# A change to a kernel

A Trainium2 kernel in raw Bass. Each change is traced through the code before it is run; then its result is given, and at the end why.

## The inputs

From the reference program:

~~~python
D_MODEL = 1024
BATCH = 1
SEQ = 256
DEPTH = 2
M_HEADS = 4
M_QK_DIM = 128
M_V_DIM = 256
M_QK_WIDTH = M_HEADS * M_QK_DIM
M_V_WIDTH = M_HEADS * M_V_DIM
M_CHUNK = 64
CONV_K = 4
A_Q_HEADS = 16
A_KV_HEADS = 4
A_HEAD_DIM = 64
A_GROUP = A_Q_HEADS // A_KV_HEADS
A_Q_WIDTH = A_Q_HEADS * A_HEAD_DIM
A_KV_WIDTH = A_KV_HEADS * A_HEAD_DIM
WINDOW = 128
N_BUCKETS = 32
MAX_DISTANCE = 128
D_FF = 4 * D_MODEL
EPS = 1e-6
IN_SIZES = (2 * M_QK_WIDTH, M_V_WIDTH, M_V_WIDTH, M_HEADS, M_HEADS,
            A_Q_WIDTH, A_KV_WIDTH, A_KV_WIDTH, D_MODEL, D_MODEL)
N_IN = sum(IN_SIZES)
DEPTH_2 = 1
HEAD_DIM = 64
N_HEADS_MOBA = 8
N_HEADS_SB = 8
W_MOBA = N_HEADS_MOBA * HEAD_DIM
W_SB = N_HEADS_SB * HEAD_DIM
MOBA_BLOCK = 256
MOBA_TOPK = 3
Q_CHUNK = 128
PEER_HEADS = 8
PEER_NKEYS = 128
PEER_N_EXPERTS = PEER_NKEYS * PEER_NKEYS
PEER_QDIM = 256
PEER_HALF = PEER_QDIM // 2
PEER_TOPK = 16
PEER_TOK_CHUNK = 128
RMS_EPS = 1e-6
IN_WIDTH = sum(IN_SPLITS)
_drawn_inputs = setup_inputs
def setup_inputs(seed=0):
    out = dict(first_inputs(seed))
    for name, value in second_inputs(seed + 1).items():
        if name != "x":
            out[name + "_2"] = value
    return out
def setup_inputs(seed=0):
    import zlib
    import numpy as np
    out = dict(_drawn_inputs(seed))
    spreads = {}
    factors = {'conv_b': 3.53,
     'b_igate': 64.0,
     'attn_sinks': 3.911,
     'norm1_g_2': 3.935,
     'norm2_g_2': 17.102,
     'final_norm_g_2': 27.971}
    for name, (base, spread) in spreads.items():
        noise = np.random.default_rng([zlib.crc32(name.encode()), seed]).standard_normal(out[name].shape)
        drawn = base * np.exp(spread * noise) if base else spread * noise
        out[name] = __import__('jax').numpy.asarray(drawn.astype(out[name].dtype))
    for name, factor in factors.items():
        out[name] = (out[name] * factor).astype(out[name].dtype)
    return out
~~~

## The kernel

This version passes the check below. Parts that the changes do not touch are left out, as marked.

~~~python
from contextlib import ExitStack, contextmanager
import numpy as np
import concourse.bass as bass
from concourse import mybir
F32 = mybir.dt.float32
F32R = mybir.dt.float32r
U32 = mybir.dt.uint32
I32 = mybir.dt.int32
ALU = mybir.AluOpType
ACT = mybir.ActivationFunctionType
X = mybir.AxisListType.X
P = 128
D, SEQ, DEPTH = 1024, 256, 2
TT = SEQ // P
KT = D // P
# ... lines 16 to 18 left out
M_HEADS, M_DK, M_DV = 4, 128, 256
# ... lines 20 to 28 left out
P_HEADS, P_KEYS, P_TOP = 8, 128, 16
HP = 2 * P_HEADS
SLOTS = P_HEADS * P_TOP
N_EXPERTS = P_KEYS * P_KEYS
RING = 3
RAW_RING = 3
UNIT = 2048
GATE_F = 64
ALL_HEADS = TT * P_HEADS
ITEMS = TT * SLOTS
# ... lines 39 to 42 left out
def route_after(g):
    first = {1: 3, 2: 14, 3: 24}.get(g, P_TOP * (g - 2) + 4)
# ... lines 45 to 47 left out
def ring_places():
    places = []
    for n in range(ITEMS):
        last = {p: m for m, p in enumerate(places)}
        places.append(min((p for p in range(PLACES) if OPEN_FROM[p] <= n), key=lambda p: (last.get(p, -1), p)))
    return places
PLACE = ring_places()
USER_BEFORE = [max((m for m in range(n) if PLACE[m] == PLACE[n]), default=None) for n in range(ITEMS)]
USES_BEFORE = [PLACE[:n].count(PLACE[n]) for n in range(ITEMS)]
SIGNALS = {
# ... lines 58 to 63 stand in the diff
    "hn_ready": "a tile is normed", "turned": "a tile of features is transposed, in PSUM",
    "x_hi": "its rounded part is made", "x_lo": "and the rest of it",
    "gate_loaded": "the gates' weights are here", "gate_hi": "their rounded part", "gate_lo": "and the rest",
    "gate_done": "their product", "gate_in": "with its bias", "gate_nabs": "minus |forget gate|", "gate_exp": "its exp",
    "gate_ln": "log(1 + exp)", "gate_row": "a step of the running sums", "gate_m": "the last one: -(B + M)",
    "gate_enm": "exp(-(B + M))", "columns_done": "a, -M and exp(-m) stand on columns, in PSUM", "acol_ready": "and in memory",
    "pads_ready": "ones beside the values, zeros before the first token", "conv_tap": "a tap of the convolution",
    "conv": "its last tap", "silu_sig": "the sigmoid of it", "silu": "its silu", "z_ready": "a - M of a head",
# ... lines 72 to 85 left out
    "g_loaded": "a norm's weights are here", "x_fin": "the first block's output", "x_gain": "half a tile ahead of its norm, times the norm's weights",
# ... lines 87 to 194 left out
SLOT = [g % RING for g in range(QUERY0 + 2)] + [(QUERY0 + h % 2) % RING for h in range(2, P_HEADS)]
USER = [max((v for v in range(g) if SLOT[v] == SLOT[g]), default=None) for g in range(len(SLOT))]
HOME = [g % RING for g in range(QUERY0 + 5)] + [RAW_RING + i for i in range(3)]
LAST_AT_HOME = [max((v for v in range(g) if HOME[v] == HOME[g]), default=None) for g in range(len(HOME))]
class Counts:
# ... lines 200 to 204 left out
    def mark(self, name, key=0, by=1):
        assert (name, self.scope, key) not in self.where, (name, key)
        self.total[name] = self.total.get(name, 0) + by
        self.where[name, self.scope, key] = self.total[name]
        return by
    def at(self, name, key=0, scope=None):
        return self.known.where[name, self.scope if scope is None else scope, key] if self.known else 1
    @contextmanager
    def within(self, scope):
        outer, self.scope = self.scope, scope
        yield
        self.scope = outer
    def unit(self, u):
        return DEPTH * NU + u if self.scope == "second" else self.scope * NU + u
def build(nc, A, out, known):
    counts = Counts(known)
    ctx = ExitStack()
    at, mark = counts.at, counts.mark
    S = {name: ctx.enter_context(nc.semaphore(name)) for name in SIGNALS}
    with ctx:
# ... lines 225 to 230 left out
        xa_hi, xa_lo, xb_hi, xb_lo = xa[:, 0], xa[:, 1], xb[:, 0], xb[:, 1]
        w_hi, w_lo = sb("w_hi", [P, RING, UNIT], F32R), sb("w_lo", [P, RING, UNIT], F32R)
# ... lines 233 to 235 left out
        x_res = sb("x_res", [P, TT, D])
        ident = sb("ident", [P, P])
# ... lines 238 to 253 left out
        raw = [view(f"raw{s}", s * UNIT, UNIT) for s in range(RAW_RING)]
# ... lines 255 to 279 left out
        gb = view("gb", o, KT * SEQ).rearrange("p (k t) -> p k t", k=KT)
        sm = view("sm", o, 2 * 384).rearrange("p (b c) -> p b c", b=2)
        o += KT * SEQ
        aq = view("aq", o, KT * SEQ).rearrange("p (k t) -> p k t", k=KT)
# ... lines 284 to 290 left out
        att_banks = ctx.enter_context(nc.psum_tensor("att", [P, 4, 512], F32))
        att = [att_banks[:, b, :] for b in range(4)]
        units, units2 = layer_units(), second_units()
# ... lines 294 to 312 left out
        g_mlp, g_next = area("mo", 0, D), area("mo", D, D)
# ... lines 314 to 354 left out
        def unit_dma(sp, u):
            g = counts.unit(u)
            src = A["units2"][u * P:(u + 1) * P, :] if counts.scope == "second" else A["units"][counts.scope, u * P:(u + 1) * P, :]
            if LAST_AT_HOME[g] is not None:
                sp.wait_ge(S["lo_ready"], LAST_AT_HOME[g] + 1)
            s = HOME[g]
            sp.dma_start(raw[s], src).then_inc(S[f"w_loaded{s}"], mark(f"w_loaded{s}", u, 16))
        def sync_program(sp):
# ... lines 363 to 370 stand in the diff
                for u, unit in enumerate(units):
                    if unit == ("mqk", 2, "F"):
                        if l > 0:
                            sp.wait_ge(S["gate_lo"], at("gate_lo", 0, l - 1))
                        sp.dma_start(gate_raw[:], A["gates"][l].rearrange("p (k n) -> p k n", k=KT)).then_inc(
                            S["gate_loaded"], mark("gate_loaded", 0, 16))
                    elif unit == ("aq", 0, "F") and l == 0:
                        sp.dma_start(bias, A["bias"].rearrange("p (h c) -> p h c", h=A_HEADS)).then_inc(
                            S["bias_loaded"], mark("bias_loaded", 0, 16))
                    elif unit == ("wo", 0, "T"):
                        sp.wait_ge(S["turned"], at("turned", ("hm", KT - 1)))
                        sp.dma_start(g_mlp, rows_of(A["norm_mlp_g"][l:l + 1, :])).then_inc(S["g_loaded"], mark("g_loaded", "mlp", 16))
                        after = A["norm_mix_g"][l + 1:l + 2, :] if l + 1 < DEPTH else A["norm1_g_2"]
                        sp.dma_start(g_next, rows_of(after)).then_inc(S["g_loaded"], mark("g_loaded", "next", 16))
                    elif unit == ("up", 2, "F") and l == DEPTH - 1:
# ... lines 386 to 392 stand in the diff
                    sp.wait_ge(S["pair_done"], at("pair_done", STEPS[-1]))
                    sp.dma_start(g_peer, rows_of(A["norm2_g_2"])).then_inc(S["g_loaded"], mark("g_loaded", "n2", 16))
                    sp.dma_start(g_last, rows_of(A["final_norm_g_2"].rearrange("(o d) -> o d", o=1))).then_inc(
                        S["g_last_loaded"], mark("g_last_loaded", 0, 16))
                    sp.wait_ge(S["x_lo"], at("x_lo", ("y2", KT - 1)))
                    for h in range(HP):
                        sp.dma_start(raw_keys[:, h, :], A["peer_sub_keys_2"][0, h // 2, h % 2]).then_inc(
# ... lines 400 to 402 left out
            for h in (0, 1, 2, 5, 6, 7, 3, 4):
                if h == 5:
                    sp.wait_ge(S["pair_mx"], at("pair_mx", (PAIRS - 1, 1, 1)))
                elif h == 7:
                    sp.wait_ge(S["y_ready"], at("y_ready", 3))
                unit_dma(sp, at_unit2["pq", h])
            sp.wait_ge(S["final_ready"], at("final_ready"))
            sp.dma_start(out[0, 0:P, :], x_res[:, 0, :]).then_inc(S["out_stored"], 16)
            sp.wait_ge(S["half_ready"], at("half_ready"))
            sp.dma_start(out[0, P:2 * P, 0:512], x_res[:, 1, 0:512]).then_inc(S["out_stored"], 16)
            sp.wait_ge(S["out_stored"], 48)
        def split_hi(act, u):
            g = counts.unit(u)
            s = SLOT[g]
            if USER[g] is not None:
                act.wait_ge(S["unit_done"], USER[g] + 1)
            act.wait_ge(S[f"w_loaded{HOME[g]}"], at(f"w_loaded{HOME[g]}", u))
            nc.scalar.copy(w_hi[:, s, :], raw[HOME[g]]).then_inc(S["hi_ready"], 1)
        def split_lo(dve, u):
            g = counts.unit(u)
# ... lines 423 to 428 stand in the diff
            pool.wait_ge(S["hi_ready"], g + 1)
            pool.wait_ge(S["lo_ready"], g)
            nc.gpsimd.tensor_tensor(w_lo[:, s, :], raw[HOME[g]], w_hi[:, s, :].bitcast(F32), ALU.subtract).then_inc(S["lo_ready"], 1)
        def passes(out_, lh, ll, rh, rl, first, last):
            nc.tensor.matmul(out_, lh, rh, start=first, stop=False)
            nc.tensor.matmul(out_, ll, rh, start=False, stop=False)
            return nc.tensor.matmul(out_, lh, rl, start=False, stop=last)
        def unit_f(banks, s, xh, xl, key, turned=None, between=lambda: None):
# ... lines 437 to 446 left out
        def unit_wide(banks, s, x2, key, between=lambda: None):
# ... lines 448 to 456 left out
        def unit_y(banks, s, xh, xl, key, turned=None):
# ... lines 458 to 467 left out
        def unit_v(banks, s, xh, xl, key):
            h, lw = whi(s, "F"), wlo(s, "F")
            for t in range(TT):
                for k in range(8):
                    tok = slice(t * P, (t + 1) * P)
                    m = passes(banks[0][:, t * 256:(t + 1) * 256], xh[:, k, tok], xl[:, k, tok],
                               h[:, k, :], lw[:, k, :], k == 0, k == 7)
            m.then_inc(S["unit_done"], mark("unit_done", key))
        def half_t(banks, s, xh, xl, t, k0, first, last, ks=range(4)):
            h, lw = whi(s, "T"), wlo(s, "T")
            tok = slice(t * P, (t + 1) * P)
            for k in ks:
# ... lines 480 to 492 stand in the diff
                    if t == 0:
                        m.then_inc(S["tile_done"], mark("tile_done", (tag, n_)))
                    else:
                        m.then_inc(S["unit_done"], mark("unit_done", ("u", u)))
        def unit_t(banks, s, xh, xl, k0, first, last, key, between=lambda: None):
            for t in range(TT):
                if t == 1:
                    between()
                m = half_t(banks, s, xh, xl, t, k0, first, last)
            m.then_inc(S["unit_done"], mark("unit_done", key))
        ssq, rstd = small[:, 0:2], small[:, 2:4]
        gain_ssq, fin_ms, fin_eps, fin_rstd = (small[:, 124 + 2 * i:126 + 2 * i] for i in range(4))
        eps_d, eps_v, idle, zero_all, idle_dve = small[:, 240:242], small[:, 242:250], small[:, 251:252], small[:, 252:253], small[:, 253:254]
        junk = hn
        def norm_act(act, tag, t):
            if tag == "mix" and counts.scope == 0:
                act.wait_ge(S["x_loaded"], at("x_loaded", t, "start"))
            elif tag == "mix":
                act.wait_ge(S["mlp_added"], at("mlp_added", (1, t), counts.scope - 1))
            elif tag == "last":
                act.wait_ge(S["x_peer"], at("x_peer", (t, 1)))
            else:
                act.wait_ge(S["emptied_dve"], at("emptied_dve", ("wo" if tag == "mlp" else "mix", 2 + t)))
            nc.scalar.activation(junk[:, t, :], x_res[:, t, :], ACT.Square, scale=D ** -0.5, accum_out=ssq[:, t:t + 1]).then_inc(
                S["ssq_ready"], mark("ssq_ready", (tag, t)))
# ... lines 518 to 524 left out
        def norm_dve(dve, tag, t, g):
            dve.wait_ge(S["rstd_ready"], at("rstd_ready", (tag, t)))
            for b in range(2):
                half = slice(512 * b, 512 * b + 512)
                nc.vector.scalar_tensor_tensor(hn[:, t, half], x_res[:, t, half], rstd[:, t:t + 1], g[:, half], ALU.mult, ALU.mult).then_inc(
                    S["hn_ready"], mark("hn_ready", (tag, t, b)))
        def tile_pe(pe, tag, t):
            for k in range(KT):
                if k % 4 == 0:
                    pe.wait_ge(S["hn_ready"], at("hn_ready", (tag, t, k // 4)))
                m = nc.tensor.transpose(att[2 * t + k // 4][:, (k % 4) * P:(k % 4 + 1) * P], hn[:, t, k * P:(k + 1) * P], ident[:])
                if k % 4 == 3:
                    m.then_inc(S["turned"], mark("turned", (tag, t, k // 4)))
        def tile_act(act, dst_hi, tag, t):
            for b in range(2):
                act.wait_ge(S["turned"], at("turned", (tag, t, b)))
                nc.scalar.copy(dst_hi[:, 4 * b:4 * b + 4, t * P:(t + 1) * P], att[2 * t + b][:].rearrange("p (k n) -> p k n", k=4)).then_inc(
                    S["x_hi"], mark("x_hi", (tag, t, b)))
        def tile_dve(dve, dst_hi, dst_lo, tag, t, halves=range(2)):
            for b in halves:
                dve.wait_ge(S["x_hi"], at("x_hi", (tag, t, b)))
                nc.vector.tensor_tensor(dst_lo[:, 4 * b:4 * b + 4, t * P:(t + 1) * P], att[2 * t + b][:].rearrange("p (k n) -> p k n", k=4),
                                        dst_hi[:, 4 * b:4 * b + 4, t * P:(t + 1) * P].bitcast(F32), ALU.subtract).then_inc(
                    S["x_lo"], mark("x_lo", (tag, t, b)))
# ... lines 549 to 561 left out
        def turn_dve(dve, dst_hi, dst_lo, tag, scale, kts=KT):
            for k in range(kts):
                dve.wait_ge(S["x_hi"], at("x_hi", (tag, k | 1)))
                ps = att[k // 2][:, (k % 2) * SEQ:(k % 2 + 1) * SEQ]
                nc.vector.scalar_tensor_tensor(dst_lo[:, k, :], ps, scale(k), dst_hi[:, k, :].bitcast(F32),
                                                   ALU.mult, ALU.subtract).then_inc(S["x_lo"], mark("x_lo", (tag, k)))
        g_i, g_f, g_n, g_e = gates[:, 0, :], gates[:, 1, :], gates[:, 2, :], gates[:, 3, :]
        g_B, g_a, g_M, g_m = gates[:, 4, :], gates[:, 5, :], gates[:, 6, :], gates[:, 7, :]
# ... lines 570 to 603 left out
        TURNED_WITHIN = {("mo", 3): 0, ("ga", 1): 1, ("ga", 3): 2, ("gb", 1): 3}
        SCORED_UNITS = {at_unit[after]: j for after, j in SCORED_AFTER.items()}
        SPLIT_EARLY = {at_unit[after] + 3 for after in SCORED_AFTER}
        def emptied(eng, name, i):
            eng.wait_ge(S["emptied_act" if name in BY_ACT else "emptied_dve"], at("emptied_act" if name in BY_ACT else "emptied_dve", (name, i)))
        def layer_pe(pe, l):
# ... lines 610 to 616 stand in the diff
                        pe.wait_ge(S["y_lo"], at("y_lo", 2 * i + 1))
                    if name == "down" and i % 2 == 0:
                        pe.wait_ge(S["ff_lo"], at("ff_lo", i + 1))
                xh, xl = (xb_hi, xb_lo) if name in ("bm", "wo", "down") else (xa_hi, xa_lo)
                return BANKS[name, i], SLOT[counts.unit(u)], xh, xl
# ... lines 622 to 629 left out
            def gate_products():
                pe.wait_ge(S["gate_lo"], at("gate_lo"))
                for k in range(KT):
                    m = passes(att[0][0:GW, 0:SEQ], gate_hi[:, k, :], gate_lo[:, k, :], xa_hi[:, k, :], xa_lo[:, k, :],
                               k == 0, k == KT - 1)
                m.then_inc(S["gate_done"], mark("gate_done"))
# ... lines 636 to 643 stand in the diff
                        m = nc.tensor.matmul(att[2][:, (2 * n_ + t) * 4:(2 * n_ + t) * 4 + 4], row[:, t * P:(t + 1) * P],
                                             ident[0:4, 0:4], start=True, stop=True)
                m.then_inc(S["columns_done"], mark("columns_done"))
            def kq(h):
# ... lines 648 to 686 left out
            def turn_probs(j):
                for c in range(3):
                    if c < 2:
                        pe.wait_ge(S["probs_scaled"], at("probs_scaled", (j, c)))
                    for g in range(GROUP):
                        m = nc.tensor.transpose(att[c][:, g * P:(g + 1) * P], lg[:, g, c * P:(c + 1) * P], ident[:])
                    m.then_inc(S["probs_turned"], mark("probs_turned", (j, c)))
# ... lines 694 to 704 left out
            def turn_hm():
                pe.wait_ge(S["ha_ready"], at("ha_ready", A_KV - 1))
                turn_pe(pe, lambda k, t: mo[:, t, k * P:(k + 1) * P], "hm", [("hm_ready", (0, 3)), ("hm_ready", (1, 3))])
            def early_tile(later):
                with counts.within(later):
                    tile_pe(pe, "mix", 0)
            if l == 0:
                tile_pe(pe, "mix", 0)
            for u, (name, i, kind) in enumerate(units):
                if (name, i) in (("mv", 1), ("wo", 3), ("up", 1), ("down", 15)):
# ... lines 715 to 721 stand in the diff
                    by_tile(pe, step, u, (0, 4), (True, False), (False, True), "up", lambda t: tile_pe(pe, "mlp", 1) if t == 0 else None, "mlp")
                elif (name, i) == ("down", 14):
                    by_tile(pe, step, u, (4, 4), (False, False), (True, True), "down",
                            lambda t: early_tile(l + 1) if t == 1 and l + 1 < DEPTH else None)
# ... lines 726 to 732 stand in the diff
                        unit_f(b, s, xh, xl, ("u", u), {("bm", 0): "hm", ("ba", 0): "ha"}.get((name, i)), between)
                    elif kind == "V":
                        unit_v(b, s, xh, xl, ("u", u))
                    elif name == "down":
                        unit_t(b, s, xh, xl, 4 * (i // 2 % 2), i < 2, False, ("u", u))
                    else:
                        unit_t(b, s, xh, xl, 4 * (i % 2), i % 2 == 0, i % 2 == 1, ("u", u), between)
# ... lines 740 to 762 left out
        def layer_act(act, l):
            def unit(name, i):
                act.wait_ge(S["unit_done"], at("unit_done", ("u", at_unit[name, i])))
            def gate_split():
                act.wait_ge(S["gate_loaded"], at("gate_loaded"))
                nc.scalar.copy(gate_hi, gate_raw[:]).then_inc(S["gate_hi"], mark("gate_hi"))
# ... lines 769 to 784 left out
            def num_take(h):
                for t in range(TT):
                    act.wait_ge(S["num_done"], at("num_done", (h, t)))
                    nc.scalar.copy(num[:, t, h, :], att[t][:, 0:VW]).then_inc(S["num_ready"], mark("num_ready", (h, t)))
# ... lines 789 to 807 left out
            def probs_take(j):
                if j >= 1:
                    act.wait_ge(S["pv_done"], at("pv_done", j - 1))
                for c in range(3):
                    act.wait_ge(S["probs_turned"], at("probs_turned", (j, c)))
                    nc.scalar.copy(pT[:, c, :, :], att[c][:].rearrange("p (h k) -> p h k", h=GROUP)).then_inc(
                        S["pT_ready"], mark("pT_ready", (j, c)))
            def ha_rounded():
                act.wait_ge(S["ha_ready"], at("ha_ready", A_KV - 1))
                unit("gb", 3)
                for k in range(0, KT, 2):
                    nc.scalar.copy(xa_hi[:, k:k + 2, :], ha[:, k:k + 2, :]).then_inc(S["x_hi"], mark("x_hi", ("ha", k + 1)))
# ... lines 820 to 822 left out
            def take(name, i):
                b = BANKS[name, i]
                if name == "mqk":
                    unit(name, i)
                    nc.scalar.copy(mqk[:, 2 * i:2 * i + 2, CONV_K - 1:CW], b[0][:].rearrange("p (n t) -> p n t", n=2)).then_inc(
                        S["emptied_act"], mark("emptied_act", (name, i)))
                elif name == "aq":
                    unit(name, i)
                    nc.scalar.mul(aq[:, 2 * i:2 * i + 2, :], b[0][:].rearrange("p (n t) -> p n t", n=2), A_DH ** -0.5).then_inc(
                        S["emptied_act"], mark("emptied_act", (name, i)))
                elif name == "av":
                    unit(name, i)
                    nc.scalar.copy(av, b[0][:].rearrange("p (t v) -> p t v", t=TT)).then_inc(
                        S["emptied_act"], mark("emptied_act", (name, i)))
                elif name == "mv" and i % 2 == 1:
                    unit(name, i)
                    for t in range(TT):
                        nc.scalar.copy(mv[:, t, i - 1:i + 1, 0:M_DV], b[t][:].rearrange("p (h v) -> p h v", h=2)).then_inc(
                            S["emptied_act"], mark("emptied_act", (name, i - 1 + t)))
                elif name == "ba":
                    act.wait_ge(S["y_ready"], at("y_ready", i))
                    nc.scalar.copy(xb_hi[:, 2 * i:2 * i + 2, :], ga[:, 2 * i:2 * i + 2, :]).then_inc(S["y_hi"], mark("y_hi", i))
                elif name == "up":
                    k0 = 4 * (i // 2 % 2) + 2 * (i % 2)
# ... lines 847 to 852 left out
                            S["ff_sq"], mark("ff_sq", i))
                        act.wait_ge(S["ff_sq"], at("ff_sq", i))
                    else:
                        act.wait_ge(S["ff_relu"], at("ff_relu", i))
# ... lines 857 to 870 stand in the diff
                    split_hi(act, u + 2)
                if (name, i) in TURNED_WITHIN:
                    probs_take(TURNED_WITHIN[name, i])
                if (name, i) == ("up", 2):
# ... lines 875 to 918 left out
        def mlp_add(dve, layer, half, t):
            with counts.within(layer):
                if t == 0:
                    dve.wait_ge(S["tile_done"], at("tile_done", ("down", half)))
                else:
                    dve.wait_ge(S["unit_done"], counts.unit(at_unit["down", 14 + half]) + 1)
                piece = x_res[:, t, 512 * half:512 * half + 512]
                nc.vector.tensor_tensor(piece, BANKS["down", 14 + half][t][:], piece, ALU.add).then_inc(
                    S["mlp_added"], mark("mlp_added", (half, t)))
        def layer_dve(dve, l):
            def unit(name, i):
                dve.wait_ge(S["unit_done"], at("unit_done", ("u", at_unit[name, i])))
            def gate_split():
                dve.wait_ge(S["gate_hi"], at("gate_hi"))
                nc.vector.tensor_tensor(gate_lo, gate_raw[:], gate_hi.bitcast(F32), ALU.subtract).then_inc(
                    S["gate_lo"], mark("gate_lo"))
            def gate_start():
                dve.wait_ge(S["gate_done"], at("gate_done"))
                bi, bf = gate_b[0:M_HEADS, l:l + 1], gate_b[GATE_F:GATE_F + M_HEADS, l:l + 1]
                nc.vector.tensor_scalar(g_i, att[0][0:M_HEADS, 0:SEQ], bi, None, ALU.add).then_inc(
                    S["gate_in"], mark("gate_in", 0))
                nc.vector.tensor_scalar(g_f, att[0][GATE_F:GATE_F + M_HEADS, 0:SEQ], bf, None, ALU.add).then_inc(
# ... lines 941 to 944 left out
            def gate_rows():
                dve.wait_ge(S["gate_ln"], at("gate_ln"))
                nc.vector.scalar_tensor_tensor(g_n, g_f, 0.0, g_e, ALU.min, ALU.subtract).then_inc(
# ... lines 948 to 952 left out
                nc.vector.tensor_tensor(g_a, g_i, g_B, ALU.subtract).then_inc(S["gate_row"], mark("gate_row", 2))
# ... lines 954 to 957 left out
                nc.vector.tensor_scalar(g_M, g_f, -1.0, None, ALU.mult).then_inc(S["gate_row"], mark("gate_row", 4))
                nc.vector.scalar_tensor_tensor(g_m, g_B, -1.0, g_f, ALU.mult, ALU.subtract).then_inc(
# ... lines 960 to 1011 left out
            def logits(j):
# ... lines 1013 to 1020 left out
                for t in range(TT):
# ... lines 1022 to 1035 left out
                    nc.vector.tensor_tensor(esink[:, 4 * t:4 * t + 4], negm[:, 4 * t:4 * t + 4], sink, ALU.subtract).then_inc(
                        S["sink_diff"], mark("sink_diff", (j, t)))
            def normalise(j):
                for t in range(TT):
# ... lines 1040 to 1047 left out
                    nc.vector.tensor_tensor(p, p, r.unsqueeze(2).broadcast_to([P, GROUP, width]), ALU.mult).then_inc(
# ... lines 1049 to 1054 left out
            def ha_rest():
                for k in range(0, KT, 2):
                    dve.wait_ge(S["x_hi"], at("x_hi", ("ha", k + 1)))
                    nc.vector.tensor_tensor(xa_lo[:, k:k + 2, :], ha[:, k:k + 2, :], xa_hi[:, k:k + 2, :].bitcast(F32),
                                            ALU.subtract).then_inc(S["x_lo"], mark("x_lo", ("ha", k + 1)))
            def take(name, i):
                b = BANKS[name, i]
                if name == "ak":
                    unit(name, i)
                    for odd in range(2):
                        ps = b[0][64 * odd:64 * odd + 64, :].rearrange("p (j t) -> p j t", j=2)
                        for half in range(2):
                            last = (odd, half) == (1, 1)
                            nc.vector.tensor_copy(ak[64 * half:64 * half + 64, odd::2, :], ps).then_inc(
# ... lines 1069 to 1080 left out
                elif name in ("bm", "ba"):
# ... lines 1082 to 1087 left out
                    if name == "ba":
# ... lines 1089 to 1092 left out
                        nc.vector.tensor_tensor(xb_lo[:, 2 * i:2 * i + 2, :], y, xb_hi[:, 2 * i:2 * i + 2, :].bitcast(F32),
                                                    ALU.subtract).then_inc(S["y_lo"], mark("y_lo", i))
# ... lines 1095 to 1098 left out
                elif name == "up":
                    k0 = 4 * (i // 2 % 2) + 2 * (i % 2)
# ... lines 1101 to 1121 left out
            def ff_rest(i):
                k0 = 4 * (i // 2 % 2) + 2 * (i % 2)
                dve.wait_ge(S["ff_hi"], at("ff_hi", i))
                nc.vector.tensor_tensor(xb_lo[:, k0:k0 + 2, :], sq[:, 2 + i % 2, :].rearrange("p (n t) -> p n t", n=2),
                                            xb_hi[:, k0:k0 + 2, :].bitcast(F32), ALU.subtract).then_inc(
                    S["ff_lo"], mark("ff_lo", i))
            def wo_add(half, t):
# ... lines 1129 to 1150 stand in the diff
            for u, (name, i, kind) in enumerate(units):
                if u - 1 in SCORED_UNITS:
                    normalise(SCORED_UNITS[u - 1])
                if 0 < u < NU - 2 and (name, i) not in (("wo", 3), ("up", 0)) and u + 2 not in SPLIT_EARLY:
                    split_lo(dve, u + 2)
# ... lines 1156 to 1195 left out
                elif (name, i) == ("wo", 3):
                    dve.wait_ge(S["tile_done"], at("tile_done", ("wo", 1)))
                    wo_add(1, 0)
                    dve.wait_ge(S["g_loaded"], at("g_loaded", "mlp"))
# ... lines 1200 to 1205 left out
                    dve.wait_ge(S["lo_ready"], counts.unit(at_unit["up", 2]))
                    split_lo(dve, at_unit["up", 2])
        def layer_pool(pool, l):
# ... lines 1209 to 1221 left out
            for t in range(TT):
                pool.wait_ge(S["consts"], at("consts", "ident", "start"))
                d = zw[:, :, 0:P] if t == 0 else zw[:, :, SEQ:384]
                nc.gpsimd.affine_select(out=d, in_=d, compare_op=ALU.is_ge, fill=NEG, base=0,
                                            pattern=[[0, M_HEADS], [1, P]], channel_multiplier=-1).then_inc(
# ... lines 1227 to 1239 left out
        def start_pool(pool):
            counts.scope = "start"
            nc.gpsimd.memset(ident[:], 0.0).then_inc(S["consts"], mark("consts", "zero"))
# ... lines 1243 to 1248 left out
            nc.gpsimd.affine_select(out=ident[:], in_=ident[:], compare_op=ALU.not_equal, fill=1.0, base=0,
                                        pattern=[[-1, P]], channel_multiplier=1).then_inc(S["consts"], mark("consts", "ident"))
# ... lines 1251 to 1255 left out
        def start_pe(pe):
            counts.scope = "start"
            pe.wait_ge(S["consts"], at("consts", "ident"))
        def start_act(act):
            counts.scope = "start"
            act.dma_start(columns[:], A["columns"]).then_inc(S["params_loaded"], mark("params_loaded", 0, 16))
# ... lines 1262 to 1293 left out
        def second_pe(pe):
            def operands(u, first_time=True):
                name, i, kind = units2[u]
                if first_time:
                    pe.wait_ge(S["lo_ready"], counts.unit(u) + 1)
# ... lines 1299 to 1302 left out
                xh, xl = (xb_hi, xb_lo) if name in ("yab", "pq") else (xa_hi, xa_lo)
# ... lines 1304 to 1324 left out
            def product(tag, p):
# ... lines 1326 to 1328 left out
                for e in range(2):
                    h = 2 * p + e
                    v0, v1 = v[:, 0, h * DH2:(h + 1) * DH2], v[:, 1, h * DH2:(h + 1) * DH2]
                    first, second = (att[2 + t][DH2 * e:DH2 * e + DH2, 3 * P:4 * P] for t in range(TT))
# ... lines 1333 to 1359 left out
            def first_queries():
                pe.wait_ge(S["lo_ready"], QUERY0 + 1)
# ... lines 1362 to 1383 left out
            def other_queries(h):
                b, s, xh, xl = operands(at_unit2["pq", h])
                unit_f(b, s, xh, xl, ("u", at_unit2["pq", h]))
            def query_piece(h, piece):
                u = at_unit2["pq", h]
                if piece == 0:
                    b, s, xh, xl = operands(u)
                else:
                    b, s, xh, xl = operands(u, False)
                hi, lo = whi(s, "F"), wlo(s, "F")
                n_, k0 = piece // 4, 2 * (piece % 4)
# ... lines 1395 to 1399 left out
            def row_times_coefficient(n):
                t = n // SLOTS
                first, last = n % SLOTS == 0, n in (SLOTS - 1, ITEMS - 2)
# ... lines 1403 to 1407 left out
                if n == SLOTS:
                    for n_ in range(2):
                        nc.tensor.matmul(row_sums[t][n_][:], ident[:], x_res[:, t, 512 * n_:512 * n_ + 512], start=True, stop=False)
                    first = False
# ... lines 1412 to 1415 left out
                nc.tensor.matmul(row_sums[t][1][:], diag[n % 4], rows_ring[PLACE[n]][:, D + 512:ROW], start=first,
                                 stop=last).then_inc(S["rows_multiplied"], 1)
            tile_pe(pe, "n1", 0)
            for u, (name, i, kind) in enumerate(units2):
# ... lines 1420 to 1427 left out
                    by_tile(pe, operands, u, (0, 4), (True, False), (False, True), "mix",
                            lambda t: tile_pe(pe, "n2", 0) if t == 1 else None)
                else:
                    b, s, xh, xl = operands(u)
                    between = (lambda: turned(*late)) if late else (lambda: None)
# ... lines 1433 to 1456 left out
        def second_act(act):
            def unit(name, i):
                act.wait_ge(S["unit_done"], at("unit_done", ("u", at_unit2[name, i])))
            def weights(tag, p):
                if tag == "m":
                    act.wait_ge(S["pair_negm"], at("pair_negm", p))
                    for e in range(2):
                        for t in range(TT):
                            piece = lg2[:, e, 0:P] if t == 0 else lg2[:, e, P:3 * P]
                            last = (e, t) == (1, 1)
# ... lines 1467 to 1478 left out
            def probs_take(tag, p):
# ... lines 1480 to 1482 left out
                for e in range(2):
                    act.wait_ge(S["pair_turned"], at("pair_turned", (tag, p, e)))
                    nc.scalar.copy(pT2[:, e, :, :], att[2 + e][:, 0:384].rearrange("p (c k) -> p c k", c=3)).then_inc(
# ... lines 1486 to 1631 left out
        def second_dve(dve):
            def unit(name, i):
                dve.wait_ge(S["unit_done"], at("unit_done", ("u", at_unit2[name, i])))
# ... lines 1635 to 1700 left out
                nc.vector.tensor_tensor(piece, BANKS["mix", 2 * half][t][:], piece, ALU.add).then_inc(
                    S["emptied_dve"], mark("emptied_dve", ("mix", 2 * half + t)))
# ... lines 1703 to 1795 left out
            def last_tile():
                for n_ in range(2):
                    half = slice(512 * n_, 512 * n_ + 512)
# ... lines 1799 to 1806 left out
                for n_ in range(2):
                    half = slice(512 * n_, 512 * n_ + 512)
# ... lines 1809 to 1833 left out
            def add_and_gain(half, t):
                mlp_add(dve, DEPTH - 1, half, t)
                dve.wait_ge(S["mlp_added"], at("mlp_added", (half, t), DEPTH - 1))
                cols = slice(512 * half, 512 * half + 512)
                nc.vector.tensor_tensor(hn[:, t, cols], x_res[:, t, cols], g_row[:, cols], ALU.mult).then_inc(
                    S["x_gain"], mark("x_gain", (t, half)))
            def both_norms(t):
                dve.wait_ge(S["rstd_ready"], at("rstd_ready", ("n1", t)))
                for b in range(2):
                    half = slice(512 * b, 512 * b + 512)
# ... lines 1844 to 2004 left out
def kernel(**inputs):
# ... lines 2006 to 2015 left out
    for _ in range(2):
        nc = bacc.Bacc("TRN2", target_bir_lowering=False, num_devices=1)
        A = {n[3:]: nc.dram_tensor(n, a.shape, F32, kind="ExternalInput").ap() for n, a in arrays.items()}
# ... lines 2019 to 2022 left out
~~~

## The check

Each version is built for the chip and then run in the instruction-level simulator with its race detector on. The run must end, and the outputs must be finite and agree with the reference within bounds. A version can fail by a data race, a semaphore race, a deadlock, NaN or inf, wrong values, a read of memory that it has not written, or a refusal by the build. The simulator fills memory that was never written with NaN and refuses most reads of bytes that still belong to an earlier tile.

## Change 1, to the kernel above

~~~diff
--- before.py
+++ after.py
@@ -58,6 +58,7 @@
     "consts": "a constant has been made", "x_loaded": "the tokens are here", "params_loaded": "a small parameter is here",
     "bias_loaded": "the window's biases are here",
     "hi_ready": "a unit's rounded part is made", "lo_ready": "and the rest of it: its raw slot is free",
+    "first_hi": "the rounded part of half of the first unit", "first_lo": "and the rest of it",
     "unit_done": "TensorE is through with a unit", "tile_done": "and with its first tile of tokens", "emptied_act": "ScalarE has emptied a product's bank",
     "emptied_dve": "VectorE has emptied a product's bank",
     "ssq_ready": "a tile's mean square", "ms_ready": "that with eps", "rstd_ready": "one over their root",
@@ -363,8 +364,10 @@
             def rows_of(w):
                 return w.broadcast_to([P, D])
             counts.scope = "start"
-            for t in range(TT):
-                sp.dma_start(x_res[:, t, :], A["x"][0, t * P:(t + 1) * P, :]).then_inc(S["x_loaded"], mark("x_loaded", t, 16))
+            def tokens(t):
+                with counts.within("start"):
+                    sp.dma_start(x_res[:, t, :], A["x"][0, t * P:(t + 1) * P, :]).then_inc(S["x_loaded"], mark("x_loaded", t, 16))
+            tokens(0)
             sp.dma_start(g_next, rows_of(A["norm_mix_g"][0:1, :])).then_inc(S["g_loaded"], mark("g_loaded", "mix", 16))
             for l in range(DEPTH):
                 counts.scope = l
@@ -386,7 +389,14 @@
                         sp.wait_ge(S["mx_ready"], at("mx_ready", (A_KV - 1, 1, GROUP - 1)))
                         sp.dma_start(g_row, rows_of(A["final_norm_g"].rearrange("(o d) -> o d", o=1))).then_inc(
                             S["g_loaded"], mark("g_loaded", "fin", 16))
-                    unit_dma(sp, u)
+                    if (l, u) == (0, 0):
+                        for half in range(2):
+                            cols = slice(half * UNIT // 2, (half + 1) * UNIT // 2)
+                            sp.dma_start(raw[HOME[0]][:, cols], A["units"][0, 0:P, cols]).then_inc(
+                                S[f"w_loaded{HOME[0]}"], mark(f"w_loaded{HOME[0]}", ("half", half) if half == 0 else 0, 16))
+                        tokens(1)
+                    else:
+                        unit_dma(sp, u)
             counts.scope = "second"
             for u, unit in enumerate(units2):
                 if unit == ("mix", 0, "T"):
@@ -423,6 +433,15 @@
             s = SLOT[g]
             dve.wait_ge(S["hi_ready"], g + 1)
             nc.vector.tensor_tensor(w_lo[:, s, :], raw[HOME[g]], w_hi[:, s, :].bitcast(F32), ALU.subtract).then_inc(S["lo_ready"], 1)
+        def first_hi(act, half):
+            cols = slice(half * UNIT // 2, (half + 1) * UNIT // 2)
+            act.wait_ge(S[f"w_loaded{HOME[0]}"], at(f"w_loaded{HOME[0]}", ("half", 0) if half == 0 else 0))
+            nc.scalar.copy(w_hi[:, SLOT[0], cols], raw[HOME[0]][:, cols]).then_inc(S["first_hi" if half == 0 else "hi_ready"], 1)
+        def first_lo(dve, half):
+            cols = slice(half * UNIT // 2, (half + 1) * UNIT // 2)
+            dve.wait_ge(S["first_hi" if half == 0 else "hi_ready"], 1)
+            nc.vector.tensor_tensor(w_lo[:, SLOT[0], cols], raw[HOME[0]][:, cols], w_hi[:, SLOT[0], cols].bitcast(F32), ALU.subtract).then_inc(
+                S["first_lo" if half == 0 else "lo_ready"], 1)
         def split_lo_by_pool(pool, u):
             g = counts.unit(u)
             s = SLOT[g]
@@ -480,13 +499,18 @@
                 m = passes(banks[t][:], xh[:, k0 + k, tok], xl[:, k0 + k, tok], h[:, k, :], lw[:, k, :],
                            first and k == 0, last and k == 3)
             return m
-        def by_tile(pe, operands, ua, k0, first, last, tag, between=lambda t: None, normed=None):
+        def by_tile(pe, operands, ua, k0, first, last, tag, between=lambda t: None, normed=None, in_halves=False):
             for t in range(TT):
                 for n_, u in enumerate((ua, ua + 1)):
                     b, s, xh, xl = operands(u, t == 0)
                     if normed:
                         pe.wait_ge(S["x_lo"], at("x_lo", (normed, t, n_)))
-                    half_t(b, s, xh, xl, t, k0[n_], first[n_], last[n_], range(3))
+                    if in_halves and t == n_ == 0:
+                        half_t(b, s, xh, xl, t, k0[n_], first[n_], last[n_], range(2))
+                        pe.wait_ge(S["lo_ready"], 1)
+                        half_t(b, s, xh, xl, t, k0[n_], first[n_], last[n_], range(2, 3))
+                    else:
+                        half_t(b, s, xh, xl, t, k0[n_], first[n_], last[n_], range(3))
                     if n_ == 1:
                         between(t)
                     m = half_t(b, s, xh, xl, t, k0[n_], first[n_], last[n_], range(3, 4))
@@ -610,7 +634,10 @@
             def step(u, first_time=True):
                 name, i, kind = units[u]
                 if first_time:
-                    pe.wait_ge(S["lo_ready"], counts.unit(u) + 1)
+                    if (l, u) == (0, 0):
+                        pe.wait_ge(S["first_lo"], 1)
+                    else:
+                        pe.wait_ge(S["lo_ready"], counts.unit(u) + 1)
                     for p in BEFORE.get((name, i), []):
                         emptied(pe, *p)
                     if name == "wo" and i < 2:
@@ -636,8 +663,9 @@
             def gate_columns():
                 pe.wait_ge(S["gate_m"], at("gate_m"))
                 for h in range(M_HEADS):
-                    m = nc.tensor.matmul(att[h // 2][:, (h % 2) * SEQ:(h % 2 + 1) * SEQ], ident[0:M_HEADS, h:h + 1].broadcast_to([M_HEADS, P]), g_M,
-                                         start=True, stop=True)
+                    nc.tensor.matmul(att[h // 2][:, (h % 2) * SEQ:(h % 2 + 1) * SEQ], ident[0:M_HEADS, h:h + 1].broadcast_to([M_HEADS, P]), g_M,
+                                     start=True, stop=True)
+            def gate_more_columns():
                 pe.wait_ge(S["gate_enm"], at("gate_enm"))
                 for n_, row in enumerate((g_a, g_m)):
                     for t in range(TT):
@@ -715,7 +743,7 @@
                     continue
                 if (name, i) == ("mv", 0):
                     by_tile(pe, step, u, (0, 4), (True, False), (False, True), "mv",
-                            lambda t: tile_pe(pe, "mix", 1) if t == 0 else None, "mix")
+                            lambda t: tile_pe(pe, "mix", 1) if t == 0 else None, "mix", l == 0)
                 elif (name, i) == ("wo", 2):
                     by_tile(pe, step, u, (0, 4), (True, False), (False, True), "wo", lambda t: tile_pe(pe, "mlp", 0) if t == 1 else None)
                 elif (name, i) == ("up", 0):
@@ -726,7 +754,8 @@
                 else:
                     b, s, xh, xl = step(u)
                     j = TURNED_WITHIN.get((name, i))
-                    between = turn_hm if (name, i) == ("gb", 3) else (lambda: None) if j is None else (lambda: turn_probs(j))
+                    within = {("gb", 3): turn_hm, ("aq", 1): gate_more_columns}.get((name, i), lambda: None)
+                    between = within if j is None else (lambda: turn_probs(j))
                     if name in ("ga", "gb") or name == "up" and i >= 4:
                         unit_wide(b, s, xa, ("u", u), between)
                     elif kind == "F":
@@ -857,14 +886,23 @@
                         act.wait_ge(S["unit_done"], at("unit_done", ("u", at_unit["down", 2 * (i // 2 - 2) + 1])))
                     nc.scalar.copy(xb_hi[:, k0:k0 + 2, :], sq[:, 2 + i % 2, :].rearrange("p (n t) -> p n t", n=2)).then_inc(
                         S["ff_hi"], mark("ff_hi", i))
-            split_hi(act, 0)
-            norm_act(act, "mix", 0)
-            split_hi(act, 1)
-            tile_act(act, xa_hi, "mix", 0)
-            norm_act(act, "mix", 1)
-            split_hi(act, 2)
+            if l == 0:
+                norm_act(act, "mix", 0)
+                first_hi(act, 0)
+                first_hi(act, 1)
+                tile_act(act, xa_hi, "mix", 0)
+                norm_act(act, "mix", 1)
+                split_hi(act, 1)
+            else:
+                split_hi(act, 0)
+                norm_act(act, "mix", 0)
+                split_hi(act, 1)
+                tile_act(act, xa_hi, "mix", 0)
+                norm_act(act, "mix", 1)
+                split_hi(act, 2)
             tile_act(act, xa_hi, "mix", 1)
             if l == 0:
+                split_hi(act, 2)
                 act.wait_ge(S["params_loaded"], at("params_loaded", 0, "start"))
             for u, (name, i, kind) in enumerate(units):
                 if 0 < u < NU - 2 and (name, i) not in (("wo", 3), ("up", 0)) and u + 2 not in SPLIT_EARLY:
@@ -1129,22 +1167,24 @@
                 piece = x_res[:, t, 512 * half:512 * (half + 1)]
                 nc.vector.tensor_tensor(piece, BANKS["wo", 2 * half][t][:], piece, ALU.add).then_inc(
                     S["emptied_dve"], mark("emptied_dve", ("wo", 2 * half + t)))
-            split_lo(dve, 0)
-            if l > 0:
+            if l == 0:
+                dve.wait_ge(S["g_loaded"], at("g_loaded", "mix", "start"))
+                norm_dve(dve, "mix", 0, g_next)
+                for half in range(2):
+                    first_lo(dve, half)
+                    tile_dve(dve, xa_hi, xa_lo, "mix", 0, [half])
+                split_lo(dve, 1)
+                norm_dve(dve, "mix", 1, g_next)
+            else:
+                split_lo(dve, 0)
                 mlp_add(dve, l - 1, 0, 0)
                 mlp_add(dve, l - 1, 1, 0)
                 dve.wait_ge(S["g_loaded"], at("g_loaded", "next", l - 1))
-            else:
-                dve.wait_ge(S["g_loaded"], at("g_loaded", "mix", "start"))
-            norm_dve(dve, "mix", 0, g_next)
-            if l > 0:
+                norm_dve(dve, "mix", 0, g_next)
                 mlp_add(dve, l - 1, 0, 1)
-            tile_dve(dve, xa_hi, xa_lo, "mix", 0)
-            if l > 0:
+                tile_dve(dve, xa_hi, xa_lo, "mix", 0)
                 mlp_add(dve, l - 1, 1, 1)
-            else:
-                split_lo(dve, 1)
-            norm_dve(dve, "mix", 1, g_next)
+                norm_dve(dve, "mix", 1, g_next)
             tile_dve(dve, xa_hi, xa_lo, "mix", 1)
             dve.wait_ge(S["lo_ready"], counts.unit(2))
             split_lo(dve, 2)
~~~

### Trace

1. The diff, hunk by hunk.
 - `SIGNALS`: two new semaphores, `first_hi` and `first_lo`.
 - `sync_program`: `tokens(0)` stays at the start, and `tokens(1)` moves behind unit 0. Unit 0 arrives as two DMAs into columns 0-1023 and 1024-2047 of `raw[0]`, both on `w_loaded0`.
 - New `first_hi` and `first_lo`: half-width splits into `w_hi`/`w_lo` slot 0.
 - `by_tile`: a flag `in_halves`, with an extra `lo_ready` wait between k=1 and k=2.
 - `step`: unit 0 waits on `first_lo`.
 - `gate_columns` is cut. The `att[2]` part becomes `gate_more_columns`, run as `between` of `("aq", 1)`.
 - `mv` passes `l == 0`.
 - ACT and DVE prologues are reordered for layer 0.

2. Counts of `w_loaded0`. The first half marks key `("half", 0)` at 16, and the second marks key 0 at 32. `first_hi(act, 0)` waits for 16 and `first_hi(act, 1)` for 32. The next unit at home 0 is u=3, which marks 48, and `split_hi` reads that number through `at`. `unit_dma` is skipped for unit 0, so no key is marked twice. `tokens` marks under "start", and `norm_act` reads `at("x_loaded", t, "start")`: 16 for tile 0, 32 for tile 1.

3. Can 16 on `w_loaded0` be met by pieces of both halves? Both DMAs are in flight on one semaphore. The Trainium skill's DMA page warns that such a wait can pass before the first DMA has wholly landed, since engines finish separately. On silicon that is a real hazard. In the model used by the check, evidence is at hand: the unchanged version issues both `x_loaded` DMAs back to back and waits for 16 for tile 0, and issues the two `g_loaded` DMAs "mlp" and "next" the same way, with a wait on "mlp". Those shapes also span 128 partitions on the SP queue, and that version passes this very check. The hazard remains as residual risk but is no predicted failure.

4. Do the half columns match the k slices? `half_t` reads `h[:, k, :]` for k 0..3, against banks of 512, so a unit of 2048 is four slices of 512. Columns 0-1023 are k=0,1, and PE runs `range(2)` before `pe.wait_ge(S["lo_ready"], 1)`, then `range(2, 3)`, then the common `range(3, 4)`. The exact view in `whi` is left out; four slices over 2048 in k-major order is what the index form shows. `first and k == 0` starts the group once, and `last and k == 3` keeps its meaning.

5. Who orders the bytes PE reads? ACT writes `w_hi[:, 0, 0:1024]` and raises `first_hi` to 1. DVE waits for it, writes `w_lo[:, 0, 0:1024]`, and raises `first_lo`. PE waits `first_lo >= 1`, so the first half's high and low parts are ordered through DVE. For the second half, `hi_ready` = 1 leads to DVE's `lo_ready` = 1, which PE awaits before k=2. A second visit (t=1) takes `operands(u, False)` with no wait, after the first already passed both.

6. Reuse of `raw[0]`: the unit-3 load waits `lo_ready >= 1`. That count comes from the second `first_lo`, issued after the first on DVE's strict FIFO queue; both ACT reads precede it through `first_hi` and `hi_ready`. Slot 0 of the split ring is reused after `unit_done`, unchanged. `hi_ready` and `lo_ready` still gain exactly one per unit, so g+1 waits stay right.

7. Prologue of layer 0 as queues. ACT: norm 0, halves 0 and 1, `tile_act` 0, norm 1, split 1, `tile_act` 1, split 2. DVE: norm 0, `first_lo(0)`, x_lo (0,0), `first_lo(1)`, x_lo (0,1), `split_lo(1)`, norm 1, x_lo tile 1, `split_lo(2)`. PE: transposes of tile 0, unit 0 k 0-2 and 3, unit 1 k 0-2, transposes of tile 1, and so on.
 Does anything close a ring? DVE norm 0 needs ACT norm 0, first in line. `tile_act` 0 needs PE's transposes, which need `hn_ready` from DVE norm 0. PE unit 1 needs `lo_ready >= 2`: DVE `split_lo(1)` needs `hi_ready >= 2`, which ACT gives before waiting for tile 1's transposes. PE's tile-1 transposes need DVE norm 1, which follows `split_lo(1)` and needs ACT norm 1, already past. `split_hi(2)` after `tile_act` 1 needs only its load; `split_lo(2)` waits `lo_ready >= 2`, met. No ring.

8. Does SP hold something up? `tokens(1)` comes after both halves with no wait before it, so tile 1 arrives unconditionally. `g_next` is loaded earlier and DVE waits on it. Between-tile state `ssq` and `rstd` is per tile, and `junk[:, t, :]` rows differ. The remaining chain of `norm_act` (lines 518-524) is left out and is not altered by the diff.

9. Layer 1's else branches: ACT keeps split 0, norm 0, split 1, tile 0, norm 1, split 2. DVE keeps split 0, the two adds, the `g_loaded` wait, norm 0, add, tile 0, add, norm 1, tile 1. Compared line by line with the old conditionals for l > 0, the sequence is identical, and `in_halves` is false.

10. `gate_more_columns`: `columns_done` moves with its last matmul. The first loop writes `att[0]`, `att[1]` earlier on the same queue, and the skill states that MATMULs complete in program order, so the later signal covers them. `gate_enm` is waited there, before `g_a` and `g_m` are read. The marking occurs once a layer, provided `unit_f` calls `between` once; its body is left out, yet it takes that parameter. Could a consumer of `columns_done` sit on DVE or ACT ahead of something PE needs to reach mid `("aq", 1)`? The call of `gate_columns` and the consumers are left out. Splits run two units ahead, at the top of each iteration, so unit `aq 1`'s weights do not hang on its neighbours' late work. Nothing printed forms a cycle or another writer of `att[2]` in that gap.

11. The `within` table: `("gb", 3)` still gives `turn_hm`, `("aq", 1)` has no entry in `TURNED_WITHIN`, and others keep `turn_probs`. Operands of the new copies are SBUF, 128 partitions, same start: legal on ACT and DVE.

12. Forecast: the riskiest new access is PE's read of half of slot 0, closed by `pe.wait_ge(S["first_lo"], 1)` and the `lo_ready` wait before k=2. Remaining doubt lies in the shared `w_loaded0` and the unprinted place of `gate_columns`. A pass is expected.

Verdict before the run: it passes the check (chance of passing: 82 in 100).

### Result

The version failed with a semaphore race.

~~~text
SemaphoreRace: Activation (I-1718) waits for semaphore $101 x_loaded >= 16, which can be met by SP (I-62) (incremented it to 16) and also by SP (I-66) (incremented it to 32): on hardware the wait may pass after either.
~~~

## Trying a fix

ACT waits for `x_loaded` >= 16; SP's I-62 raises it to 16 and I-66 to 32. These are `tokens(0)` and `tokens(1)`, and neither the wait nor the first load orders the second. Formerly `split_hi(act, 0)` preceded `norm_act`: its `w_loaded0` wait was for a DMA queued behind both token loads. By the Trainium skill's DMA page, its strongly ordered increments land after those loads' writes. The change puts `norm_act(act, "mix", 0)` first, so step 3's evidence lapses. The same slip is in `w_loaded0`: `first_hi(act, 0)` waits for 16 while the second half, unordered, raises it to 32. Each load in flight needs its own semaphore. Delaying the second loads would order them too, but would stall SP's queue and the early loads.

~~~diff
--- before.py
+++ after.py
@@ -60,4 +60,5 @@
     "hi_ready": "a unit's rounded part is made", "lo_ready": "and the rest of it: its raw slot is free",
     "first_hi": "the rounded part of half of the first unit", "first_lo": "and the rest of it",
+    "first_loaded": "half of the first unit is here", "x_rest_loaded": "the second tile of tokens is here",
     "unit_done": "TensorE is through with a unit", "tile_done": "and with its first tile of tokens", "emptied_act": "ScalarE has emptied a product's bank",
     "emptied_dve": "VectorE has emptied a product's bank",
@@ -367,5 +368,6 @@
             def tokens(t):
                 with counts.within("start"):
-                    sp.dma_start(x_res[:, t, :], A["x"][0, t * P:(t + 1) * P, :]).then_inc(S["x_loaded"], mark("x_loaded", t, 16))
+                    loaded = "x_loaded" if t == 0 else "x_rest_loaded"
+                    sp.dma_start(x_res[:, t, :], A["x"][0, t * P:(t + 1) * P, :]).then_inc(S[loaded], mark(loaded, t, 16))
             tokens(0)
             sp.dma_start(g_next, rows_of(A["norm_mix_g"][0:1, :])).then_inc(S["g_loaded"], mark("g_loaded", "mix", 16))
@@ -393,6 +395,6 @@
                         for half in range(2):
                             cols = slice(half * UNIT // 2, (half + 1) * UNIT // 2)
-                            sp.dma_start(raw[HOME[0]][:, cols], A["units"][0, 0:P, cols]).then_inc(
-                                S[f"w_loaded{HOME[0]}"], mark(f"w_loaded{HOME[0]}", ("half", half) if half == 0 else 0, 16))
+                            loaded = "first_loaded" if half == 0 else f"w_loaded{HOME[0]}"
+                            sp.dma_start(raw[HOME[0]][:, cols], A["units"][0, 0:P, cols]).then_inc(S[loaded], mark(loaded, 0, 16))
                         tokens(1)
                     else:
@@ -436,5 +438,6 @@
         def first_hi(act, half):
             cols = slice(half * UNIT // 2, (half + 1) * UNIT // 2)
-            act.wait_ge(S[f"w_loaded{HOME[0]}"], at(f"w_loaded{HOME[0]}", ("half", 0) if half == 0 else 0))
+            loaded = "first_loaded" if half == 0 else f"w_loaded{HOME[0]}"
+            act.wait_ge(S[loaded], at(loaded, 0))
             nc.scalar.copy(w_hi[:, SLOT[0], cols], raw[HOME[0]][:, cols]).then_inc(S["first_hi" if half == 0 else "hi_ready"], 1)
         def first_lo(dve, half):
@@ -531,5 +534,6 @@
         def norm_act(act, tag, t):
             if tag == "mix" and counts.scope == 0:
-                act.wait_ge(S["x_loaded"], at("x_loaded", t, "start"))
+                loaded = "x_loaded" if t == 0 else "x_rest_loaded"
+                act.wait_ge(S[loaded], at(loaded, t, "start"))
             elif tag == "mix":
                 act.wait_ge(S["mlp_added"], at("mlp_added", (1, t), counts.scope - 1))
~~~

`x_loaded`, `x_rest_loaded` and `first_loaded` each receive one increment of 16, so no other load can meet their waits. `w_loaded0` again reaches 16 with unit 0; unit 3's increment comes after `lo_ready` >= 1, hence after ACT's wait. Two more semaphores must fit the 256 on the core, of which some are reserved, and a left-out reader of `x_loaded` key 1 would break. The first fault may also have hidden trouble around `gate_more_columns`, whose consumers are not printed. A pass is likely. Chance of passing: 77 in 100.

The patched version passed the check.

The run confirms the cause, and the patch cures it: neither token load, and neither half of unit 0, can fill the other's count any longer. It gives up no overlap; two semaphores are its price. No run tested the `first_loaded` part alone, and the version was not run on a chip. "Each load in flight needs its own semaphore" is too wide: a wait ordered after both increments, as with `g_loaded` "mlp", is safe.

## Why change 1 failed

An increment that a wait for at least a count did not count is safe when it is ordered after the wait, and also when it is ordered after the increments that were counted; it races only when it is ordered after neither. For `tokens(1)` neither holds. Before the change, ScalarE's wait for unit 0, in `split_hi(act, 0)`, very likely put both increments ahead of the norm's wait.

On a chip the failing version could be harmed: the Trainium skill's DMA page says that a later DMA's early engine completions can fill an earlier one's count, so the norm may read a partly landed tile. Not run on a chip.

The trace in hindsight. Step 3 went wrong. It cited the warning about two DMAs on one semaphore, applied it to `w_loaded0`, then dismissed it because the unchanged version "waits for 16 for tile 0" and passes. It assumed that wait was unprotected. The removed lines show `split_hi(act, 0)` ahead of `norm_act(act, "mix", 0)`; the new branch starts with `norm_act`. Step 7 listed that new order but tested it only for a ring.

Step 3's other comparison fails likewise: VectorE waits `tile_done` of ("wo", 1) before `g_loaded` "mlp", and the unit whose product raises it, the second of the pair that starts at ("wo", 2), is loaded after both `g_loaded` DMAs. Step 8 saw that `tokens(1)` follows with no wait and treated this as harmless. Step 2's totals are right but prove no order. Step 12 called the shared `w_loaded0` residual doubt. It is a second fault of the same kind, though no message names it; the patched version removes it with `first_loaded`.

To carry over. When a change moves a wait ahead of others in an engine's queue, or gives its semaphore another increment, list the waits that still precede it. Then check whether an increment that it does not count could meet the count, being ordered after neither the wait nor the counted increments.
